# One-core transformer layers mixing several attentions, a recurrence and gated feed-forward

A Trainium2 kernel in Tile, and a series of changes to it. Each change is traced through the code, then its result is given.

The kernel runs `depth` layers over 512 tokens of width 1024 on one core, written as generator threads that yield the engine they need next and are interleaved by a scheduler at build time. Work tiles come from a pool of 74 slots and eight PSUM banks, which `need`, `acq`, `take` and `give` count as tokens; the framework derives the semaphores from the tiles that each instruction touches. Nearly every product is an `mm3`: operands are split into a high and a low float32r part, and three matmuls accumulate in one PSUM region. In `unit_b`, neighbourhood attention takes two query tiles of 128 tokens (8 rows by 16 columns) and scores each against two key tiles in the halves of `b`. It adds mask minus bias from `cm`, applies `AF.Exp` to the minimum minus each entry, transposes the weights and multiplies them by the value tiles.

## The inputs

The reference program's inputs, by name, type and shape:

~~~text
x: float32 [1, 512, 1024]
mix_norm_pre: float32 [2, 1024]
mix_norm_post: float32 [2, 1024]
w_in: float32 [2, 1024, 3104]
gla_w_gate: float32 [2, 2, 16, 256]
gla_b_gate: float32 [2, 2, 256]
gla_norm: float32 [2, 256]
na_rpb: float32 [2, 4, 15, 31]
lru_conv_w: float32 [2, 4, 256]
lru_conv_b: float32 [2, 256]
lru_w_a: float32 [2, 2, 4, 64, 64]
lru_b_a: float32 [2, 2, 256]
lru_w_x: float32 [2, 2, 4, 64, 64]
lru_b_x: float32 [2, 2, 256]
lru_lambda: float32 [2, 2, 256]
w_out: float32 [2, 1024, 1024]
ffn_norm_pre: float32 [2, 1024]
ffn_norm_post: float32 [2, 1024]
ffn_w_in: float32 [2, 1024, 5632]
ffn_w_out: float32 [2, 2816, 1024]
~~~

## The kernel

This version passes the check below. Parts that the changes do not touch are left out, as marked.

~~~python
from contextlib import ExitStack
import numpy as np
import concourse.bass as bass
from concourse import mybir
from concourse.masks import make_identity
F32 = mybir.dt.float32
F32R = mybir.dt.float32r
U32 = mybir.dt.uint32
AF = mybir.ActivationFunctionType
ALU = mybir.AluOpType
PSUM = bass.MemoryType.PSUM
P = 128
L = 512
D = 1024
KD = D // P
NT = L // P
FF = 2816
KF = FF // P
EPS = 1e-6
NEG = -1.0e30
NM = 74
NW = 4
RES = 0
NF = 6
NP = 3
TAIL = 8
XBACK = 5
STAGE = 20
GEXTRA = 0
GW = 5000
AHEAD = 6
DLIM = 3
WARM = 10
SLACK = 0
CUTS = ((0, 256), (256, 512))
NV = 44
V_BG, V_CW, V_CB, V_BA, V_BX, V_LAM, V_GN, V_GM, V_GF = 0, 4, 12, 14, 18, 22, 26, 28, 36
COLS = {}
_o = 0
for _n, _w in (("qa", 256), ("ka", 256), ("va", 256), ("ga", 256), ("za", 32), ("qb", 256), ("kb", 256),
               ("vb", 256), ("xc", 256), ("gc", 256), ("qd", 256), ("kd", 256), ("vd", 256)):
    COLS[_n] = (_o, _o + _w)
    _o += _w
ORDER = ("xc0", "xc1", "gc0", "gc1", "qa0", "ka0", "za", "v", "qd0", "kd0", "qa1", "ka1", "qd1", "kd1",
         "qb0", "kb0", "vb0", "qb1", "kb1", "vb1", "ga0", "ga1")
MT = [n for n in ORDER if n not in ("v", "za")]
W2_AT = sum(n != "za" for n in ORDER[:ORDER.index("v")])
Y_ORDER = (4, 5, 6, 7, 0, 1, 2, 3)
def f32(a):
    return np.ascontiguousarray(a, dtype=np.float32)
def layout(inp, depth):
    out = {"x": f32(inp["x"].reshape(L, D))}
    for n in ("mix_norm_post", "ffn_norm_post"):
        out[n] = f32(inp[n])
    w = inp["w_in"]
    pick = lambda n: w[:, :, COLS[n][0]:COLS[n][1]]
    mt = lambda n: pick(n[:2])[:, :, int(n[2]) * P:int(n[2]) * P + P].reshape(depth, KD, P, P).transpose(0, 2, 1, 3)
    out["w1"] = f32(np.stack([mt(n) for n in MT], 1).reshape(depth, 20, P, KD * P))
    vv = np.concatenate([pick("va"), pick("vd")], 2).reshape(depth, KD // 2, 2, P, 512)
    out["w2"] = f32(vv.transpose(0, 1, 3, 2, 4).reshape(depth, KD // 2, P, 1024))
    out["wz"] = f32(pick("za").reshape(depth, KD, P, 32).transpose(0, 2, 1, 3).reshape(depth, P, KD * 32))
    wo = inp["w_out"].reshape(depth, KD, P, 2, 512)[:, list(Y_ORDER)]
    wo = wo.reshape(depth, KD // 2, 2, P, 2, 512).transpose(0, 4, 1, 3, 2, 5)
    out["wo"] = f32(wo.reshape(depth, 2, KD // 2, P, 1024))
    w1 = inp["ffn_w_in"].reshape(depth, KD, P, 2, KF, P).transpose(0, 4, 3, 2, 1, 5)
    out["wf1"] = f32(w1.reshape(depth, KF, 2, P, KD * P))
    w2 = inp["ffn_w_out"].reshape(depth, KF // 2, 2, P, 2, 512).transpose(0, 4, 1, 3, 2, 5)
    out["wf2"] = f32(w2.reshape(depth, 2, KF // 2, P, 1024))
    vec = np.zeros((P, depth, NV), np.float32)
    col = lambda a, n: a.reshape(depth, -1, P).transpose(2, 0, 1)
    vec[:, :, V_BG:V_BG + 4] = col(inp["gla_b_gate"], 4)
    vec[:, :, V_CW:V_CW + 8] = col(inp["lru_conv_w"], 8)
    vec[:, :, V_CB:V_CB + 2] = col(inp["lru_conv_b"], 2)
    vec[:, :, V_BA:V_BA + 4] = col(inp["lru_b_a"], 4)
    vec[:, :, V_BX:V_BX + 4] = col(inp["lru_b_x"], 4)
    vec[:, :, V_LAM:V_LAM + 4] = col(inp["lru_lambda"], 4)
    vec[:, :, V_GN:V_GN + 2] = col(inp["gla_norm"], 2)
    vec[:, :, V_GM:V_GM + 8] = col(inp["mix_norm_pre"], 8)
    vec[:, :, V_GF:V_GF + 8] = col(inp["ffn_norm_pre"], 8)
    out["vec"] = f32(vec.reshape(P, depth * NV))
    wg = np.zeros((depth, 4, 2, 16, 2, 256), np.float32)
    for e in range(2):
        wg[:, :, e, :, e, :] = inp["gla_w_gate"][:, None, e]
    out["wg"] = f32(wg.reshape(depth, P, 512))
    wl = np.zeros((depth, 2, 64, 2, 2, 2, 2, 64), np.float32)
    for i, n in enumerate(("lru_w_a", "lru_w_x")):
        a = inp[n].reshape(depth, 2, 2, 2, 64, 64)
        for hh in range(2):
            wl[:, hh, :, :, i, :, hh, :] = a[:, :, :, hh].transpose(0, 3, 1, 2, 4)
    out["wl"] = f32(wl.reshape(depth, P, 1024))
    rp = np.zeros((depth, 4, 15, 47), np.float32)
    rp[:, :, :, 8:39] = inp["na_rpb"]
    r, c = np.arange(8), np.arange(16)
    ri = (r[None, :] - r[:, None] + 7)[:, None, :, None]
    ci = (np.arange(32)[None, :] - c[:, None] + 15)[None, :, None, :]
    ri, ci = np.broadcast_arrays(ri, ci)
    bias = rp[:, :, ri, ci].reshape(depth, 4, P, 256).transpose(0, 2, 1, 3)
    out["rpb"] = f32(bias.reshape(depth, P, 1024))
    m = np.full((3, 16, 2, 8, 16), -NEG, np.float32)
    for v, t in enumerate((0, 1, 3)):
        for cq in range(16):
            qc = 16 * t + cq
            s = min(max(qc - 8, 0), 48)
            for j in range(2):
                kt = t + j if t < 3 else 3 * j
                for ck in range(16):
                    if kt == 0:
                        kc = ck if ck < 8 else 48 + ck
                    else:
                        kc = 16 * kt - 8 + ck
                    if s <= kc < s + 16:
                        m[v, cq, j, :, ck] = 0.0
    m = np.broadcast_to(m.reshape(3, 1, 16, 256), (3, 8, 16, 256)).reshape(3, P, 256)
    out["nam"] = f32(m.transpose(1, 0, 2).reshape(P, 768))
    dl = np.arange(P)[:, None] + 384 - np.arange(896)[None, :]
    cnt = (np.abs(dl) <= 64).astype(int) + ((dl % 4 == 0) & (np.abs(dl) <= 256)) + (dl % 16 == 0)
    out["dlm"] = f32(np.where(cnt > 0, -np.log(np.maximum(cnt, 1)), -NEG))
    pos = np.arange(L, dtype=np.float32)
    inv = np.power(np.float32(10000.0), (-np.arange(0, 64, 2, dtype=np.float32) / np.float32(64)))
    ang = inv.astype(np.float32)[:, None] * pos[None, :]
    cos, sin = np.cos(ang), np.sin(ang)
    out["rope"] = f32(np.concatenate([np.tile(np.concatenate([cos, cos]), (2, 1)),
                                      np.tile(np.concatenate([-sin, sin]), (2, 1))], 1))
    s, t = np.arange(P)[:, None], np.arange(P)[None, :]
    out["tri"] = f32(np.concatenate([s <= t, s >= t], 1))
    out["rst"] = f32(np.broadcast_to(np.arange(L + 1) % P != 0, (P, L + 1)))
    return out
class Timed:
    def __init__(self, b, eng, kind):
        self.b, self.eng, self.kind = b, eng, kind
    def __getattr__(self, name):
        f = getattr(self.eng, name)
        def call(out, *a, **k):
            n = 1
            for s in out.shape[1:]:
                n *= s
            kind = self.kind
            src = a[0] if a and not isinstance(a[0], float) else out
            bank = src.tensor.name[:2] in ("bd", "bx")
            aps = sum(not isinstance(v, (int, float, str)) for v in a[1:] + tuple(k.values()) if hasattr(v, "shape"))
            if kind == "P":
                if name == "transpose":
                    t = 109.0
                else:
                    m = 1
                    for s in a[0].shape[1:]:
                        m *= s
                    t = max(n / 2.4, m / 1.2) + 3
            elif kind == "A":
                t = (51 if bank else 94) + n * 0.833
                if name == "activation" and (aps or "accum_out" in k):
                    t += 93
            elif kind == "V":
                fast = name in ("tensor_scalar", "tensor_copy") and not bank
                t = 70 + n * (0.52 if fast else 1.04)
                if name in ("scalar_tensor_tensor", "tensor_scalar") and aps and n > 16:
                    t += 60
            elif kind == "G":
                t = 110 + n * (3.4 if name == "tensor_copy" else 2.15)
                if ALU.pow in a:
                    t = 300 + 160 * n
            else:
                t = 60
            self.b.cost += t
            return f(out, *a, **k)
        return call
TABLES = {AF.Exp: (0,), AF.Tanh: (0, 2, 11, 18), AF.Sqrt: (3,), AF.Ln: (5,),
          AF.Gelu_apprx_tanh: (11,), AF.Silu: (18,)}
SWITCH = 1290.0
LAT = {"PP": 0, "PA": 197, "PV": 196, "AA": 115, "AV": 131, "AG": 175, "AP": 67, "VV": 127, "VA": 128, "VG": 155,
       "VP": 77, "GG": 60, "GV": 60, "GA": 75, "GP": 60}
class Thread:
    def __init__(self, gen, pri, seq):
        self.gen, self.pri, self.seq = gen, pri, seq
        self.ready, self.after, self.eng, self.func, self.cond = 0.0, 0.0, None, None, None
class Builder:
    def __init__(self, ctx, tc, d, out, depth, dbg=None):
        self.tc, self.nc, self.d, self.out, self.depth, self.ctx = tc, tc.nc, d, out, depth, ctx
        self.dbg = dbg or {}
        nc = tc.nc
        self.pe, self.act, self.dve, self.pool = (Timed(self, e, k) for e, k in (
            (nc.tensor, "P"), (nc.scalar, "A"), (nc.vector, "V"), (nc.gpsimd, "G")))
        pool = lambda n, b, **k: ctx.enter_context(tc.tile_pool(name=n, bufs=b, **k))
        self.cp = pool("cp", 1)
        self.mp = pool("mp", NM)
        self.wsp = pool("wsp", 2)
        self.whp = pool("whp", NW)
        self.wlp = pool("wlp", NW)
        self.sp = pool("sp", 16)
        self.banks = {n: pool("p" + n, b, space=PSUM) for n, b in (("d", 3), ("x", 5))}
        self.tok = {"d": [0.0] * 3, "x": [0.0] * 5, "m": [0.0] * NM, "w": [0.0] * NW, "s": [0.0] * 2, "q": [0.0]}
        self.n = 0
        self.clock = {"P": 600.0, "A": 1900.0, "V": 700.0, "G": 2900.0, "D": 580.0}
        self.threads, self.fresh, self.freed, self.line = [], [], [], []
        self.table, self.cur, self.cost, self.seq = None, None, 0.0, 0
        self.start, self.moved, self.norming = 0.0, 0.0, 8
    def nm(self, s):
        self.n += 1
        return f"{s}{self.n}"
    def m(self, dt=F32, n=512):
        return self.mp.tile([P, n], dt, tag="m", name=self.nm("m"))
    def mr2(self):
        return self.m(F32R), self.m(F32R)
    def small(self, n=16):
        return self.sp.tile([P, n], F32, tag=f"s{n}", name=self.nm("s"))
    def dump(self, name, ap):
        if name in self.dbg:
            self.nc.sync.dma_start(self.dbg[name], ap)
    def clear_att(self):
        for i in range(4):
            self.nc.gpsimd.memset(self.att[i // 2][i % 2], 0.0)
    def spawn(self, gen, pri=5):
        self.seq += 1
        self.fresh.append(Thread(gen, pri, self.seq))
    def take(self, what, n=1):
        q = self.tok[what]
        q.sort()
        self.cur.after = max([self.cur.after] + q[:n])
        del q[:n]
    def give(self, what, n=1):
        self.freed += [what] * n
    def acq(self, which):
        while not self.tok[which]:
            yield lambda: self.tok[which]
        self.take(which)
        return self.banks[which].tile([P, 512], F32, tag=which, name=self.nm("b" + which))
    def need(self, n, keep=RES):
        if keep:
            me = object()
            self.line.append(me)
            yield lambda: self.line[0] is me and len(self.tok["m"]) >= n + keep
            self.line.pop(0)
        else:
            yield lambda: len(self.tok["m"]) >= n
        self.take("m", n)
# ... lines 236 to 263 left out
    def switch(self, th):
        return th.func in TABLES and self.table not in TABLES[th.func]
# ... lines 266 to 297 left out
    def dma(self, out, in_, size):
        self.nc.sync.dma_start(out, in_)
        self.cost += 475.0
        self.moved = max(self.moved, self.start + self.cost + 650.0) + size / 360.0
    def mm3(self, out, a, b, first=True, last=True):
        mm = self.pe.matmul
        mm(out, a[0], b[0], start=first, stop=False)
        mm(out, a[0], b[1], start=False, stop=False)
        mm(out, a[1], b[0], start=False, stop=last)
    def split(self, hl, src, eng="V", extra=GEXTRA):
        hi, lo = hl
        yield "A"
        self.act.copy(hi, src)
        if eng == "VG":
            eng = "G" if self.clock["G"] + extra < self.clock["V"] else "V"
        yield eng
        (self.dve if eng == "V" else self.pool).tensor_tensor(lo, src, hi.bitcast(F32), ALU.subtract)
    def transposes(self, bank, src, n=4):
        for i in range(n):
            s = slice(i * P, (i + 1) * P)
            self.pe.transpose(bank[:, s], src[:, s], self.ident)
    def stream(self):
# ... lines 320 to 336 left out
    def w_load(self):
        for i, (src, kind) in enumerate(self.stream()):
# ... lines 339 to 342 left out
            if k == "s":
                st = self.wsp.tile([P, 1024], F32, tag="ws", name=self.nm("ws"))
# ... lines 345 to 353 left out
    def w_split(self, i, st, kind, stage):
        yield lambda: self.wnext == i
        self.wnext += 1
        if kind == "w":
            yield lambda: self.tok["w"]
            self.take("w")
            w = (self.whp.tile([P, 512], F32R, tag="wh", name=self.nm("wh")),
                 self.wlp.tile([P, 512], F32R, tag="wl", name=self.nm("wl")), "w", 1)
# ... lines 362 to 369 left out
    def w_get(self):
        i = self.wuse
        yield lambda: i in self.wrdy
        self.wuse += 1
        return self.wrdy.pop(i)
    def gain(self, name, l):
        g = [self.m(), self.m()]
        for i in range(2):
            self.nc.sync.dma_start(g[i], self.d[name][l:l + 1, i * 512:(i + 1) * 512].to_broadcast([P, 512]))
        return g
    def rstd(self, acc):
        yield "V"
        ms, r = self.small(1), self.small(1)
        self.dve.scalar_tensor_tensor(ms, acc[:, 0:1], EPS, acc[:, 1:2], ALU.add, ALU.add)
        yield "G"
        self.pool.tensor_tensor(r, ms, self.mhalf[:, 0:1], ALU.pow)
        return r
    def square(self, acc, i, src):
        yield "A"
        j = self.m()
        self.act.activation(j, src, AF.Square, scale=1 / 32, accum_out=acc[:, i:i + 1])
    def pre_norm(self, t, gi, h, ok, keep):
        acc = self.small(2)
        for i in range(2):
            yield from self.square(acc, i, self.x[t][i])
        r = yield from self.rstd(acc)
        for i in range(2):
            self.spawn(self.pre_half(t, i, r, gi, h, ok, keep), t - NT)
    def pre_half(self, t, i, r, gi, h, ok, keep):
        x, ts = self.x[t][i], slice(t * P, (t + 1) * P)
        yield "V"
        hn = self.m()
# ... lines 402 to 417 left out
    def spill(self, t, i, x, gi):
        if gi != V_GM:
            yield "D"
            self.xs[t][i] = self.xd[t][i]
            self.dma(self.xs[t][i], x, 262144)
        self.give("m")
        self.gone += 1
    def unspill(self):
        yield lambda: self.gone == 2 * NT
        self.gone = 0
        yield from self.need(2 * NT)
        for t in range(NT):
            yield "D"
            for i in range(2):
                self.x[t][i] = self.m()
                self.dma(self.x[t][i], self.xs[t][i], 262144)
            self.back.append(t)
    def first_half(self, t, y, bank, g, acc, res):
        yield from self.square(acc, 0, y)
        yield from self.gained(t, 0, y, bank, g, self.att[t // 2][t % 2], res)
# ... lines 438 to 452 left out
    def gained(self, t, i, y, bank, g, j, res):
        yield "V"
        self.dve.tensor_tensor(j, y, g, ALU.mult)
        self.give(bank)
        res[t, i] = j
    def put(self, t, i, xs):
        yield "D"
        self.dma(self.out[t * P:(t + 1) * P, i * 512:(i + 1) * 512], xs, 262144)
    def consts(self):
# ... lines 462 to 464 left out
        for n, w in (("rope", 1024), ("dlm", 896), ("nam", 768), ("rst", L + 1)):
            ld[n] = cp.tile([P, w], F32, name=n)
            self.dma(ld[n], d[n], 4 * P * w)
        self.rope, self.dlm, self.nam, self.rst = (ld[n] for n in ("rope", "dlm", "nam", "rst"))
        self.tri = cp.tile([P, 256], U32, name="tri")
# ... lines 470 to 473 left out
        of = cp.tile([P, 2], F32, name="of")
# ... lines 475 to 477 left out
        self.ob = cp.tile([P, 2], F32R, name="ob")
        self.dve.tensor_copy(self.ob, of)
        self.c_ok = True
    def softplus(self):
        n = 4 * self.depth
        lam = self.vec.rearrange("p (l v) -> p l v", v=NV)[:, :, V_LAM:V_LAM + 4]
        sv = lambda s: self.cp.tile([P, n], F32, name="lru_" + s)
# ... lines 485 to 487 left out
        self.hvec = self.cp.tile([P, self.depth * NV], F32, name="hvec")
# ... lines 489 to 516 left out
    def hv(self, l, i):
        return self.hvec[:, l * NV + i:l * NV + i + 1]
    def v(self, l, i):
        return self.vec[:, l * NV + i:l * NV + i + 1]
    def mpart(self, h, bank, c0=0, c1=L, w=None):
        new = not w
        for k in range(KD):
# ... lines 524 to 527 left out
            elif not new:
                a = w[k // 4]
            s = slice((k % 4) * P, (k % 4) * P + P)
            if k % 2 == 0:
                yield "P"
            self.mm3(bank[:, c0:c1], (a[0][:, s], a[1][:, s]), (h[0][k][:, c0:c1], h[1][k][:, c0:c1]),
                     k == 0, k == KD - 1)
            if k % 4 == 3 and (w is None or c1 == L):
                self.give(*a[2:])
    def parts(self, h, ok, kinds, cuts, done):
        n = len(kinds)
        w, b = [[] for _ in range(n)], []
        for c0, c1 in cuts:
            yield lambda: all(ok.count(t) == 2 for t in range(c0, c1, P))
            for i in range(n):
                if len(b) == i:
                    b.append((yield from self.acq(kinds[i])))
                yield from self.mpart(h, b[i], c0, c1, w[i])
                if c1 == L:
                    done(i, b)
# ... lines 548 to 631 left out
    def z_out(self, b, st):
        yield from self.need(1)
        z = self.m(F32R)
        yield "A"
        self.act.copy(z[0:64], b[0:64])
        yield "V"
        self.dve.tensor_tensor(z[64:128], b[0:64], z[0:64].bitcast(F32), ALU.subtract)
        self.give("x")
        self.give("m")
        st["zT"] = z
    def v_proj(self, l, h, st):
# ... lines 643 to 645 left out
        for k in range(KD):
            w = yield from self.w_get()
            for t in range(NT):
                if t % 2 == 0:
                    yield "P"
                a = (h[0][k][:, t * P:(t + 1) * P], h[1][k][:, t * P:(t + 1) * P])
                self.mm3(b[t], a, w, k == 0, k == KD - 1)
            self.give(*w[2:])
        for t in range(NT):
# ... lines 655 to 702 left out
    def y_out(self, k, f):
        yield from self.need(2, 0)
        y = self.mr2()
        yield from self.split(y, f, "VG")
        self.give("m")
        self.y[k] = y
    def gate_c(self, l, j, e, i, hl, c, st, res):
        u = (e * 2 + i) * 2 + j
        wl = st["wl"][u // 4]
        s = slice((u % 4) * P, (u % 4) * P + P)
        b = yield from self.acq("x")
        yield "P"
        self.mm3(b, (wl[0][:, s], wl[1][:, s]), hl)
        o = self.m()
        yield "A:Tanh"
# ... lines 718 to 739 left out
        yield "V"
        r = slice(None, None, -1) if e else slice(None)
        self.dve.tensor_tensor_scan(th[:, r], a[:, r], o[:, r], 0.0, ALU.mult, ALU.add)
        self.cost += 70
# ... lines 744 to 766 left out
    def rope_d(self, n, o, sw, cos, sin, qk):
# ... lines 768 to 772 left out
        self.pool.tensor_tensor(o, o, sw, ALU.add)
        s = [slice(0, 64), slice(64, 128)]
        hl = self.mr2()
        yield "A"
# ... lines 777 to 790 left out
                self.dve.tensor_tensor(hl[a][s[1 - a]], o[s[a]], hl[a][s[a]].bitcast(F32), ALU.subtract)
        self.give("m", 2)
        qk[n] = hl
    def soft_d(self, a, t, qk, e, res):
        q, k = qk["qd"], qk["kd"]
        s, ts = slice(64 * a, 64 * a + 64), slice(t * P, (t + 1) * P)
        b = yield from self.acq("x")
        yield "P"
        self.pe.matmul(b, q[a][:, ts], k[a], start=True, stop=False)
        self.pe.matmul(b, q[a][s, ts], k[2][s], start=False, stop=True)
        mx, den, rd = self.small(1), self.small(1), self.small(1)
        yield "V"
        self.dve.tensor_tensor_reduce(e, b, self.dlm[:, 384 - t * P:896 - t * P], 1.0, 3.0e38, ALU.add, ALU.min,
                                      accum_out=mx)
        self.give("x")
        yield "A:Exp"
        self.act.activation(e, e, AF.Exp, scale=-1.0, bias=mx, accum_out=den)
        yield "V"
        self.dve.reciprocal(rd, den)
        self.cost += 60
        self.dve.tensor_scalar(e, e, rd, None, ALU.mult)
        res[t] = 1
    def unit_d(self, j, a, u, qk, st):
        es, res = [self.m(), self.m()], {}
        for i in range(2):
            self.spawn(self.soft_d(a, 2 * u + i, qk, es[i], res), PRI["kd"])
        yield lambda: len(res) == 2
        p = []
        for g in range(2):
            tb = yield from self.acq("x")
            yield "P"
            for c in range(2):
                for i in range(2):
                    o, n = (2 * c + i) * P, (2 * g + c) * P
                    self.pe.transpose(tb[:, o:o + P], es[i][:, n:n + P], self.ident)
            p.append(self.mr2())
            yield from self.split(p[g], tb)
            self.give("x")
        ob = yield from self.acq("x")
        o = ob[:, 0:256]
        vs = (2 * j + a) * P
        for g in range(2):
            yield "P"
            for c in range(2):
                v, cs = st[f"vd{2 * g + c}"], slice(c * 256, (c + 1) * 256)
                high, low = (o, v[:, vs:vs + P], p[g][0][:, cs]), (o[0:64], v[:, vs:vs + 64], p[g][1][:, cs])
                last = g == c == 1
                if last:
                    self.pe.matmul(*low, start=False, stop=False)
                self.pe.matmul(*high, start=g == c == 0, stop=last)
                if not last:
                    self.pe.matmul(*low, start=False, stop=False)
        self.give("m", 5)
        w0, w1 = es[0][0:64, 0:256], es[0][0:64, 256:512]
        yield "A"
        self.act.copy(w0, o[64:128])
        yield "V"
        self.dve.tensor_tensor(w1, o[0:64], w0, ALU.add)
        self.give("x")
        y = self.y[6 + j]
        s, ts = slice(64 * a, 64 * a + 64), slice(2 * u * P, 2 * u * P + 256)
        yield from self.split((y[0][s, ts], y[1][s, ts]), w1)
        self.give("m")
        self.ynum[6 + j] -= 1
        if f"yd{j}" in self.dbg and not self.ynum[6 + j]:
            self.dumpy(f"yd{j}", y)
    def dumpy(self, name, y):
        q = self.m()
        self.nc.vector.tensor_tensor(q, y[0].bitcast(F32), y[1].bitcast(F32), ALU.add)
        self.dump(name, q)
    def mix_b(self, l, j, st):
        yield lambda: self.c_ok and f"qb{j}" in st and f"kb{j}" in st
        yield from self.need(5)
        rp = self.m()
        yield "D"
        self.dma(rp, self.d["rpb"][l, :, j * 512:(j + 1) * 512], 262144)
        vb = st.pop(f"vb{j}")
        b = yield from self.acq("x")
        yield "P"
        self.transposes(b, vb)
        v = self.mr2()
        yield from self.split(v, b)
        self.give("x")
        self.give("m")
        q, k = st.pop(f"qb{j}"), st.pop(f"kb{j}")
        self.y[2 + j] = self.mr2()
        self.ynum[2 + j] = 4
        for a in range(2):
            for tt in range(2):
                yield from self.need(4, 0)
                self.spawn(self.unit_b(j, a, tt, q, k, v, rp), PRI["vb"])
        yield lambda: not self.ynum[2 + j]
        self.give("m", 7)
    def unit_b(self, j, a, tt, q, k, v, rp):
        s = slice(64 * a, 64 * a + 64)
        offs = {0: (8, 8), 1: (0, 16), 2: (0, 16), 3: (8, -8)}
        rv = rp[:, a * 256:a * 256 + 256].rearrange("p (r i) -> p r i", r=8)
        cm = self.m()
        g = lambda ap: ap.rearrange("p (r c) -> p r c", r=8)
        yield "G"
        for i in range(2):
            t = 2 * tt + i
            vi = (0, 1, 1, 2)[t]
            for jj in range(2):
                f = offs[t][0] + offs[t][1] * jj
                self.pool.tensor_tensor(g(cm[:, i * 256 + jj * P:i * 256 + (jj + 1) * P]),
                                        g(self.nam[:, vi * 256 + jj * P:vi * 256 + (jj + 1) * P]),
                                        rv[:, :, f:f + 16], ALU.subtract)
        b = yield from self.acq("x")
        yield "P"
        for i in range(2):
            t = 2 * tt + i
            ts = slice(t * P, (t + 1) * P)
            w = (q[0][s, ts], q[1][s, ts])
            ks = slice(t, t + 2) if t < 3 else slice(0, 4, 3)
            self.mm3(b[:, i * 256:i * 256 + 256], w, [c.rearrange("p (n c) -> p n c", n=NT)[s, ks] for c in k])
        e = self.m()
        mx, den, rd = self.small(2), self.small(2), self.small(2)
        hs = [slice(i * 256, i * 256 + 256) for i in range(2)]
        yield "V"
        for i in range(2):
            self.dve.tensor_tensor_reduce(e[:, hs[i]], b[:, hs[i]], cm[:, hs[i]], 1.0, 3.0e38, ALU.add, ALU.min,
                                          accum_out=mx[:, i:i + 1])
        self.give("x")
        self.give("m")
        yield "A:Exp"
        for i in range(2):
            self.act.activation(e[:, hs[i]], e[:, hs[i]], AF.Exp, scale=-1.0, bias=mx[:, i:i + 1],
                                accum_out=den[:, i:i + 1])
        yield "V"
        self.dve.reciprocal(rd, den)
        self.cost += 60
        for i in range(2):
            self.dve.tensor_scalar(e[:, hs[i]], e[:, hs[i]], rd[:, i:i + 1], None, ALU.mult)
        tb = yield from self.acq("x")
        yield "P"
        self.transposes(tb, e)
        p = self.mr2()
        yield from self.split(p, tb)
        self.give("x")
        ob = yield from self.acq("x")
        yield "P"
        for i in range(2):
            t = 2 * tt + i
            for jj in range(2):
                o = (t + jj if t < 3 else 3 * jj) * P
                vv = (v[0][:, o + a * 64:o + a * 64 + 64], v[1][:, o + a * 64:o + a * 64 + 64])
                cs = slice(i * 256 + jj * P, i * 256 + (jj + 1) * P)
                self.mm3(ob[0:64, i * P:(i + 1) * P], vv, (p[0][:, cs], p[1][:, cs]), jj == 0, jj == 1)
        self.give("m", 3)
        y = self.y[2 + j]
        nat = lambda ap: ap[s].rearrange("p (r t c) -> p t r c", t=4, r=8)[:, 2 * tt:2 * tt + 2]
        yield from self.split((nat(y[0]), nat(y[1])), ob[0:64, 0:256].rearrange("p (t r c) -> p t r c", t=2, r=8))
        self.give("x")
        self.ynum[2 + j] -= 1
        if f"yb{j}" in self.dbg and not self.ynum[2 + j]:
            self.dumpy(f"yb{j}", y)
    def mix_a(self, l, p, st):
        yield lambda: self.c_ok and (p == 0 or "a0" in st)
        res = {}
        for e in range(2):
            self.spawn(self.dir_a(l, p, e, st, res), PRI["ka"])
        yield lambda: ("att", 0) in res and ("att", 1) in res
        st.pop(f"qa{p}"), st.pop(f"ka{p}")
        self.give("m", 2)
        yield from self.need(6, 0)
        am = []
        for a in range(2):
            sm = self.m()
            yield "G"
            self.pool.tensor_tensor(sm, self.att[a][0], self.att[a][1], ALU.add)
            am.append(self.mr2())
            yield from self.split(am[a], sm, "VG")
        yield lambda: all(("S", e) in res for e in range(2)) and all(f"v{t}" in st for t in range(NT))
        oc = self.m()
        S, qi = [res[("S", e)] for e in range(2)], [res[("qi", e)] for e in range(2)]
        for a in range(2):
            s = slice(64 * a, 64 * a + 64)
            vs = slice(p * P + a * 64, p * P + a * 64 + 64)
            ob = yield from self.acq("x")
            for t in range(NT):
                yield "P"
                ts = slice(t * P, (t + 1) * P)
                v, m = st[f"v{t}"], am[t // 2]
                cs = slice((2 * (t % 2) + a) * P, (2 * (t % 2) + a + 1) * P)
                self.mm3(ob[0:64, ts], (v[0][:, vs], v[1][:, vs]), (m[0][:, cs], m[1][:, cs]), True, False)
                todo = [(0, t - 1)] * (t > 0) + [(1, t)] * (t < NT - 1)
                for i, (e, n) in enumerate(todo):
                    ns = slice(n * 64, n * 64 + 64)
                    self.mm3(ob[0:64, ts], (S[e][0][s, ns], S[e][1][s, ns]), (qi[e][0][s, ts], qi[e][1][s, ts]),
                             False, i == len(todo) - 1)
            yield "A"
            self.act.copy(oc[s], ob[0:64])
            self.give("x")
        self.give("m", 10)
        st[f"a{p}"] = 1
        st["vdone"] = st.get("vdone", 0) + 1
        if st["vdone"] == 4:
            self.give("m", 8)
        sq = self.m()
        yield "A"
        self.act.activation(sq, oc, AF.Square, scale=0.125)
        sh = self.mr2()
        yield from self.split(sh, sq)
        b = yield from self.acq("x")
        yield "P"
        for t in range(NT):
            ts = slice(t * P, (t + 1) * P)
            self.pe.matmul(b[:, 2 * t:2 * t + 2], sh[0][:, ts], self.ob, start=True, stop=False)
            self.pe.matmul(b[:, 2 * t:2 * t + 2], sh[1][:, ts], self.ob, start=False, stop=True)
        rb, rr = self.small(8), self.small(8)
        yield "V"
        self.dve.tensor_scalar(rb, b[:, 0:8], EPS, None, ALU.add)
        self.give("x")
        yield "G"
        self.pool.tensor_tensor(rr, rb, self.mhalf[:, 0:8], ALU.pow)
        rm = sq
        c8 = lambda ap: ap.rearrange("p (n c) -> p n c", n=8)
        yield "A"
        self.act.copy(c8(rm), rr.rearrange("p (n c) -> p n c", c=1).to_broadcast([P, 8, 64]))
        tb = yield from self.acq("x")
        yield "P"
        self.transposes(tb, rm)
        yield "V"
        self.dve.tensor_tensor(oc, oc, tb, ALU.mult)
        self.give("x")
        yield lambda: f"ga{p}" in st
        yield "V"
        self.dve.scalar_tensor_tensor(oc, oc, self.hv(l, V_GN + p), st.pop(f"ga{p}"), ALU.mult, ALU.mult)
        self.dump(f"ya{p}", oc)
        self.give("m", 4)
        yield from self.y_out(p, oc)
    def dir_a(self, l, p, e, st, res):
        u = 2 * e + p
        c4 = lambda ap: ap.rearrange("p (n c) -> p n c", n=NT)
        bc = lambda ap, n: ap.rearrange("p (n c) -> p n c", c=1).to_broadcast([P, NT, n])
        mid, last = (63, 127) if e == 0 else (64, 0)
        yield lambda: "zT" in st and "wg" in st
        yield from self.need(5)
        b = yield from self.acq("x")
        yield "P"
# ... lines 1032 to 1049 left out
        yield "V"
        r = slice(None, None, -1) if e else slice(None)
        self.dve.tensor_tensor_scan(ex[:, r], self.rst[:, e:e + L][:, r], ls[:, r], 0.0, ALU.mult, ALU.add)
        bm, bl = c4(ex)[:, :, mid], c4(ex)[:, :, last]
# ... lines 1054 to 1076 left out
        yield "A"
        s = [slice(0, 64), slice(64, 128)]
        for a in range(2):
            self.act.copy(self.qz[0][s[a], :, a], c4(e1)[s[a]])
# ... lines 1081 to 1099 left out
    def att_a(self, e, g, k, res):
        b = yield from self.acq("x")
        yield "P"
        for i in range(2):
            t = 2 * g + i
            ts = slice(t * P, (t + 1) * P)
            self.mm3(b[:, i * 256:(i + 1) * 256], (k[0][:, ts], k[1][:, ts]), [q[:, t] for q in self.qz])
        yield "V"
        c4 = lambda ap: ap.rearrange("p (o c) -> p o c", o=NT)
# ... lines 1109 to 1114 left out
    def state_a(self, p, e, kl, sm, st, res):
# ... lines 1116 to 1131 left out
        for c in range(3):
            t = c + e
            ts, vs = slice(t * P, (t + 1) * P), slice(p * P, (p + 1) * P)
            v = st[f"v{t}"]
            self.mm3(b[:, c * P:(c + 1) * P], (kn[0][:, ts], kn[1][:, ts]), (v[0][:, vs], v[1][:, vs]))
        yield "A"
        for a in range(2):
            s = slice(64 * a, 64 * a + 64)
            self.act.copy(n3(kv)[s], b[s, 0:384].rearrange("p (c a v) -> p a v c", c=3, a=2)[:, a])
        self.give("x")
        yield "V"
        r = slice(191, None, -1) if e else slice(0, 192)
        self.dve.tensor_tensor_scan(kv[:, r], dk[:, r], kv[:, r], 0.0, ALU.mult, ALU.add)
        S = self.mr2()
# ... lines 1146 to 1148 left out
    def new_h(self):
        return [self.m(F32R) for _ in range(KD)], [self.m(F32R) for _ in range(KD)]
# ... lines 1151 to 1178 left out
    def yok(self, k):
        return k in self.y and not self.ynum.get(k, 0)
    def mix_out(self, l, g, gi, h, ok):
# ... lines 1182 to 1185 left out
        for i in range(KD):
# ... lines 1187 to 1192 left out
            for t in range(NT):
                if t % 2 == 0:
                    yield "P"
                ts = slice(t * P, (t + 1) * P)
                self.mm3(b[t], (y[k][0][:, ts], y[k][1][:, ts]), w, i == 0, i == KD - 1)
            self.give(*w[2:])
        res, acc = {}, [self.small(2) for _ in range(NT)]
# ... lines 1200 to 1204 left out
        for t in range(NT):
            ts = slice(t * P, (t + 1) * P)
            dst = yield from self.acq("x")
            for i in range(KD):
# ... lines 1209 to 1211 left out
                if i % 2 == 0:
                    yield "P"
                self.mm3(dst, (y[k][0][:, ts], y[k][1][:, ts]), w2[i], i == 0, i == KD - 1)
                if t == NT - 1:
                    self.give(*w2[i][2:])
# ... lines 1217 to 1219 left out
        def done(i, b):
            if i % 2:
                self.spawn(self.ffn_act(i // 2, b[i - 1:i + 1], f), 2)
# ... lines 1223 to 1244 left out
    def ffn_out(self, l, g, gi, h, ok, f):
# ... lines 1246 to 1249 left out
        for half in range(2):
            for n in banks[half]:
                b[half].append((yield from self.acq(n)))
            for k in range(KF):
# ... lines 1254 to 1258 left out
                for t in range(NT):
                    if t % 2 == 0:
                        yield "P"
                    ts = slice(t * P, (t + 1) * P)
                    self.mm3(b[half][t], (f[k][0][:, ts], f[k][1][:, ts]), w, k == 0, k == KF - 1)
                self.give(*w[2:])
                if half:
# ... lines 1266 to 1272 left out
        for t in range(NT):
            ts = slice(t * P, (t + 1) * P)
            for k, w in tw:
                if k % 2 == 0:
                    yield "P"
                self.mm3(b[1][t], (f[k][0][:, ts], f[k][1][:, ts]), w, False, k == KF - 1)
                if t == NT - 1:
                    self.give(*w[2:])
# ... lines 1281 to 1303 left out
    def build(self):
# ... lines 1305 to 1307 left out
        dp = self.ctx.enter_context(self.tc.tile_pool(name="dp", bufs=1, space=bass.MemoryType.DRAM))
        self.xd = [[dp.tile([P, 512], F32, name=f"xd{t}{i}") for i in range(2)] for t in range(NT)]
        self.xs = [[self.d["x"][t * P:(t + 1) * P, i * 512:(i + 1) * 512] for i in range(2)] for t in range(NT)]
        self.vec = self.cp.tile([P, self.depth * NV], F32, name="vec")
        self.ident = self.cp.tile([P, P], F32, name="ident")
        make_identity(nc, self.ident)
        warm = self.banks["d"].tile([P, 512], F32, tag="d", name="warm")
        for i in range(WARM):
            nc.tensor.matmul(warm[:, 0:P], self.ident, self.ident, start=True, stop=True)
        self.mhalf = self.cp.tile([P, 16], F32, name="mhalf")
        nc.vector.memset(self.mhalf, -0.5)
        self.att = [[self.cp.tile([P, 512], F32, name=f"att{i}{j}") for j in range(2)] for i in range(2)]
        self.clear_att()
        self.qz = []
        for i in range(2):
            q = self.cp.tile([P, 1024], F32R, name=f"qz{i}")
# ... lines 1324 to 1331 left out
    def first(self, t):
        yield from self.need(2, 0)
        yield "D"
        for i in range(2):
            if t == 1 and i == 0:
                self.dma(self.vec, self.d["vec"], 45056)
            self.x[t][i] = self.m()
            self.dma(self.x[t][i], self.xs[t][i], 262144)
        yield from self.pre_norm(t, V_GM, self.h0, self.ok0, False)
    def late(self):
        yield lambda: self.wuse >= 2 * NF - 2
        for q in self.qz:
            for t in range(NT):
                yield "G"
                self.pool.tensor_copy(q[:, t], self.att[0][0][:, 0:256].rearrange("p (a c) -> p a c", a=2))
        yield from self.consts()
        yield from self.softplus()
PRI = {"xc": 3, "ka": 4, "kd": 5, "vb": 6}
def program(depth, arrays, dbg=()):
    import concourse.bacc as bacc
    import concourse.tile as tile
    nc = bacc.Bacc("TRN2", target_bir_lowering=False, num_devices=1)
    d = {n: nc.dram_tensor(f"in_{n}", a.shape, F32, kind="ExternalInput").ap() for n, a in arrays.items()}
    out = nc.dram_tensor("out", (L, D), F32, kind="ExternalOutput").ap()
    dd = {n: nc.dram_tensor(f"dbg_{n}", s, F32, kind="ExternalOutput").ap() for n, s in dict(dbg).items()}
    with tile.TileContext(nc) as tc, ExitStack() as ctx:
        b = Builder(ctx, tc, d, out, depth, dd)
        with tc.manual_schedule():
            b.build()
    return nc
def kernel(**inputs):
    from concourse.bass_utils import run_bass_kernel_spmd
    inputs = {n: np.asarray(a) for n, a in inputs.items()}
    depth = inputs["w_in"].shape[0]
    arrays = layout(inputs, depth)
    nc = program(depth, arrays)
    r = run_bass_kernel_spmd(nc, [{f"in_{n}": a for n, a in arrays.items()}], core_ids=[0])
    return r.results[0]["out"].reshape(1, L, D)
~~~

## The check

Each version is built for the chip and then run in the instruction-level simulator with its race detector on. The run must end, and the outputs must be finite and agree with the reference within bounds. A version can fail by a data race (a PSUM bank conflict among them), a semaphore race, a deadlock, NaN or inf, wrong values, a read of memory that it has not written, or a refusal by the build. The simulator fills memory that was never written with NaN and refuses most reads of bytes that still belong to an earlier tile. Tile gives a tile its slot at its first write; tiles of one tag take their slots in the order in which the code first writes them, while other ready work may be reordered; a deadlock over slots is found when the kernel is built.

## Change 1, to the kernel above

~~~diff
--- before.py
+++ after.py
@@ -102,7 +102,7 @@
             qc = 16 * t + cq
             s = min(max(qc - 8, 0), 48)
             for j in range(2):
-                kt = t + j if t < 3 else 3 * j
+                kt = (t + j) % 4
                 for ck in range(16):
                     if kt == 0:
                         kc = ck if ck < 8 else 48 + ck
@@ -883,7 +883,7 @@
         self.give("m", 7)
     def unit_b(self, j, a, tt, q, k, v, rp):
         s = slice(64 * a, 64 * a + 64)
-        offs = {0: (8, 8), 1: (0, 16), 2: (0, 16), 3: (8, -8)}
+        offs = {0: (8, 8), 1: (0, 16), 2: (0, 16), 3: (0, 8)}
         rv = rp[:, a * 256:a * 256 + 256].rearrange("p (r i) -> p r i", r=8)
         cm = self.m()
         g = lambda ap: ap.rearrange("p (r c) -> p r c", r=8)
@@ -902,8 +902,13 @@
             t = 2 * tt + i
             ts = slice(t * P, (t + 1) * P)
             w = (q[0][s, ts], q[1][s, ts])
-            ks = slice(t, t + 2) if t < 3 else slice(0, 4, 3)
-            self.mm3(b[:, i * 256:i * 256 + 256], w, [c.rearrange("p (n c) -> p n c", n=NT)[s, ks] for c in k])
+            if t < 3:
+                ks = slice(t * P, t * P + 256)
+                self.mm3(b[:, i * 256:i * 256 + 256], w, (k[0][s, ks], k[1][s, ks]))
+            else:
+                for jj, kt in enumerate((3, 0)):
+                    ks = slice(kt * P, kt * P + P)
+                    self.mm3(b[:, i * 256 + jj * P:i * 256 + (jj + 1) * P], w, (k[0][s, ks], k[1][s, ks]))
         e = self.m()
         mx, den, rd = self.small(2), self.small(2), self.small(2)
         hs = [slice(i * 256, i * 256 + 256) for i in range(2)]
@@ -933,7 +938,7 @@
         for i in range(2):
             t = 2 * tt + i
             for jj in range(2):
-                o = (t + jj if t < 3 else 3 * jj) * P
+                o = ((t + jj) % 4) * P
                 vv = (v[0][:, o + a * 64:o + a * 64 + 64], v[1][:, o + a * 64:o + a * 64 + 64])
                 cs = slice(i * 256 + jj * P, i * 256 + (jj + 1) * P)
                 self.mm3(ob[0:64, i * P:(i + 1) * P], vv, (p[0][:, cs], p[1][:, cs]), jj == 0, jj == 1)
~~~

For query tile 3, the key tiles are taken in the order 3, 0 instead of 0, 3, in the mask, `offs`, the score matmuls and the value offset `o`. Two things are to be checked: whether mask, bias, scores and values name the same key tile in each half `jj`, and whether the separate `mm3` groups in `b` leave each other's finished columns intact.

For `t` = 3, `(t + j) % 4` gives `kt` 3, then 0; for 0 and 1 it gives the same pairs as the removed line. Column i of `rv` stands for key column 16t + i − 8. Tile 3 holds columns 40–55, so its window starts at 0. The part of tile 0 inside the window is `48 + ck` from `ck` = 8, so its window starts at 8. `3: (0, 8)` yields 0 and 8. `enumerate((3, 0))` scores tile 3 into columns 256–383 of `b` and tile 0 into 384–511, and `((t + jj) % 4) * P` is 384, then 0. All four name tile 3, then tile 0.

`b` is one 2 KiB bank. With `tt` = 1 it receives three groups: columns 0–255, 256–383 and 384–511. The Trainium skill's PSUM page states that an opening matmul clears the bank's written bits, not its data, and its TensorE page that matmuls complete in program order. Each group's three matmuls have therefore landed before the next opening, and none returns to finished columns. The sums stand when `tensor_tensor_reduce` reads them.

Verdict: it passes the check.

Result: the version passed the check.

## Change 2, to the kernel above

~~~diff
--- before.py
+++ after.py
@@ -102,7 +102,7 @@
             qc = 16 * t + cq
             s = min(max(qc - 8, 0), 48)
             for j in range(2):
-                kt = t + j if t < 3 else 3 * j
+                kt = (t + j) % 4
                 for ck in range(16):
                     if kt == 0:
                         kc = ck if ck < 8 else 48 + ck
@@ -883,7 +883,7 @@
         self.give("m", 7)
     def unit_b(self, j, a, tt, q, k, v, rp):
         s = slice(64 * a, 64 * a + 64)
-        offs = {0: (8, 8), 1: (0, 16), 2: (0, 16), 3: (8, -8)}
+        offs = {0: (8, 8), 1: (0, 16), 2: (0, 16), 3: (0, 8)}
         rv = rp[:, a * 256:a * 256 + 256].rearrange("p (r i) -> p r i", r=8)
         cm = self.m()
         g = lambda ap: ap.rearrange("p (r c) -> p r c", r=8)
~~~

For query tile 3, the mask built in `layout` and the bias windows in `offs` take key tile 3 first and key tile 0 second. Two things are to be checked: whether each half of `cm` describes the key tile that `ks` puts in that half of `b`, and whether the value tile at `o` matches the key tile behind each half of `p`.

`layout` fills the mask for `t` = 3 with tile 3 in half 0 and tile 0 in half 1, and `3: (0, 8)` takes the bias windows in that order. `ks` is `slice(0, 4, 3)`, so columns 256–383 of `b` hold scores against key tile 0 and 384–511 against key tile 3. For query column 48 (`cq` = 0), `s` is 40: tile 3, columns 40–55, is open for all 16 `ck`, and tile 0, columns 0–7 and 56–63, is filled with 1e30. `cm` opens the half that scores tile 0 and closes the half that scores tile 3.

After `AF.Exp` the closed half has weight 0, so every weight lies on keys outside the window 40–55. The bias windows are swapped against `ks` as well, but they only adjust weights that the mask has left open.

`(t + jj if t < 3 else 3 * jj) * P` is 0, then 384, which matches the tiles behind the halves of `p`. The values are paired correctly with weights on the wrong keys, so `y` is wrong.

Verdict: it gives wrong values.

Result: the version gave wrong values.

~~~text
output 0 (1, 512, 1024): relative error 4.112e-02 (under 2e-2 is asked for); farthest at (0, 240, 93): 1.8856481313705444 for -0.9416899681091309
~~~

## Change 3, to the kernel above

~~~diff
--- before.py
+++ after.py
@@ -102,7 +102,7 @@
             qc = 16 * t + cq
             s = min(max(qc - 8, 0), 48)
             for j in range(2):
-                kt = t + j if t < 3 else 3 * j
+                kt = (t + j) % 4
                 for ck in range(16):
                     if kt == 0:
                         kc = ck if ck < 8 else 48 + ck
@@ -883,7 +883,7 @@
         self.give("m", 7)
     def unit_b(self, j, a, tt, q, k, v, rp):
         s = slice(64 * a, 64 * a + 64)
-        offs = {0: (8, 8), 1: (0, 16), 2: (0, 16), 3: (8, -8)}
+        offs = {0: (8, 8), 1: (0, 16), 2: (0, 16), 3: (0, 8)}
         rv = rp[:, a * 256:a * 256 + 256].rearrange("p (r i) -> p r i", r=8)
         cm = self.m()
         g = lambda ap: ap.rearrange("p (r c) -> p r c", r=8)
@@ -933,7 +933,7 @@
         for i in range(2):
             t = 2 * tt + i
             for jj in range(2):
-                o = (t + jj if t < 3 else 3 * jj) * P
+                o = ((t + jj) % 4) * P
                 vv = (v[0][:, o + a * 64:o + a * 64 + 64], v[1][:, o + a * 64:o + a * 64 + 64])
                 cs = slice(i * 256 + jj * P, i * 256 + (jj + 1) * P)
                 self.mm3(ob[0:64, i * P:(i + 1) * P], vv, (p[0][:, cs], p[1][:, cs]), jj == 0, jj == 1)
~~~

For query tile 3, the mask in `layout`, the bias windows in `offs` and the value offset `o` take key tile 3 first and key tile 0 second. Two things are to be checked: whether the value tile at `o` is the key tile whose weights fill that half of `p`, and whether each half of `cm` describes the key tile that `ks` scores in `b`.

`ks` for `t` = 3 is `slice(0, 4, 3)`: columns 256–383 of `b` score key tile 0 and 384–511 key tile 3. `e` keeps these columns, and `self.transposes(tb, e)` sends each block of 128 to the same columns of `tb`, so the `jj` = 0 half of `p` carries weights from tile 0. `((t + jj) % 4) * P` is 384 for `jj` = 0 and 0 for `jj` = 1. Weights from tile 0 multiply values of tile 3, and weights from tile 3 multiply values of tile 0, for all 128 queries.

Half 0 of `cm` holds tile 3's mask and bias window over tile 0's scores. For `cq` from 8 on, both masks open exactly `ck` 8–15, so there the mask does no harm, but the bias and the pairing do: the score of key column 56 takes the bias of column 48 and weighs value column 48. For `cq` below 8 the masks differ as well, a further fault that enters before the softmax. At `cq` = 0, scores against columns 0–7 and 56–63 weigh the values of 40–55. All these faults end in the same wrong `y`.

Verdict: it gives wrong values.

Result: the version gave wrong values.

~~~text
output 0 (1, 512, 1024): relative error 5.823e-02 (under 2e-2 is asked for); farthest at (0, 53, 658): -2.6946043968200684 for 1.3441438674926758
~~~
